# A change to a kernel

A Trainium2 kernel in Tile. Each change is traced through the code before it is run; then its result is given, and at the end why.

## The inputs

From the reference program:

~~~python
D_MODEL = 1024
BATCH = 1
SEQ = 1024
DEPTH = 1
EPS = 1e-6
CHUNK = 64
GLA_HEADS = 4
GLA_DK = 128
GLA_DV = 256
GLA_QK = GLA_HEADS * GLA_DK
GLA_V = GLA_HEADS * GLA_DV
GLA_GATE_RANK = 16
GLA_GATE_TEMP = 16.0
RET_HEADS = 4
RET_DK = 256
RET_DV = 512
RET_QK = RET_HEADS * RET_DK
RET_V = RET_HEADS * RET_DV
ROPE_BASE = 10000.0
IN_SPLITS = (GLA_QK, GLA_QK, GLA_V, GLA_V, GLA_GATE_RANK, RET_QK, RET_QK, RET_V, RET_V, D_MODEL, D_MODEL)
D_IN = sum(IN_SPLITS)
N_GROUPS = 4
EXPERTS_PER_GROUP = 8
N_EXPERTS = N_GROUPS * EXPERTS_PER_GROUP
TOP_K_IN_GROUP = 2
EXPERT_HIDDEN = 512
EXPERT_BLOCK = 128
kernel_name = "hybrid_gla_retnet_hmoe_block"
_drawn_inputs = setup_inputs
def setup_inputs(seed: int = 0) -> dict:
    key = jax.random.key(seed)
    ks = jax.random.split(key, 24)
    f32 = jnp.float32
    def nrm(k, shape, scale):
        return jax.random.normal(k, shape, f32) * scale
    x = jax.random.normal(ks[0], (BATCH, SEQ, D_MODEL), f32)
    offsets = jax.random.randint(ks[1], (BATCH, 1), 0, 512)
    positions = (jnp.arange(SEQ, dtype=jnp.int32)[None, :] + offsets).astype(jnp.int32)
    return {
        "x": x,
        "positions": positions,
        "norm_mix_w": 1.0 + nrm(ks[2], (DEPTH, D_MODEL), 0.02),
        "w_in": nrm(ks[3], (DEPTH, D_MODEL, D_IN), D_MODEL ** -0.5),
        "gla_gk_up": nrm(ks[4], (DEPTH, GLA_GATE_RANK, GLA_QK), GLA_GATE_RANK ** -0.5),
        "gla_gk_bias": nrm(ks[5], (DEPTH, GLA_QK), 0.1),
        "gla_norm_w": 1.0 + nrm(ks[6], (DEPTH, GLA_DV), 0.02),
        "w_branch_gla": nrm(ks[7], (DEPTH, GLA_V, D_MODEL), GLA_V ** -0.5),
        "ret_norm_w": 1.0 + nrm(ks[8], (DEPTH, RET_V), 0.02),
        "w_branch_ret": nrm(ks[9], (DEPTH, RET_V, D_MODEL), RET_V ** -0.5),
        "w_out": nrm(ks[10], (DEPTH, D_MODEL, D_MODEL), D_MODEL ** -0.5),
        "norm_ffn_w": 1.0 + nrm(ks[11], (DEPTH, D_MODEL), 0.02),
        "router_group_w": nrm(ks[12], (DEPTH, D_MODEL, N_GROUPS), D_MODEL ** -0.5),
        "router_group_b": nrm(ks[13], (DEPTH, N_GROUPS), 0.01),
        "router_expert_w": nrm(ks[14], (DEPTH, N_GROUPS, D_MODEL, EXPERTS_PER_GROUP), D_MODEL ** -0.5),
        "router_expert_b": nrm(ks[15], (DEPTH, N_GROUPS, EXPERTS_PER_GROUP), 0.01),
        "expert_w_gate": nrm(ks[16], (DEPTH, N_EXPERTS, D_MODEL, EXPERT_HIDDEN), D_MODEL ** -0.5),
        "expert_w_up": nrm(ks[17], (DEPTH, N_EXPERTS, D_MODEL, EXPERT_HIDDEN), D_MODEL ** -0.5),
        "expert_w_down": nrm(ks[18], (DEPTH, N_EXPERTS, EXPERT_HIDDEN, D_MODEL), EXPERT_HIDDEN ** -0.5),
        "norm_final_w": 1.0 + nrm(ks[19], (D_MODEL,), 0.02),
    }
def setup_inputs(seed=0):
    import zlib
    import numpy as np
    out = dict(_drawn_inputs(seed))
    spreads = {}
    factors = {'gla_norm_w': 11.023,
     'ret_norm_w': 13.012,
     'router_group_b': 20.84,
     'router_expert_b': 15.628,
     'norm_final_w': 8.027,
     'norm_ffn_w': 3.246}
    for name, (base, spread) in spreads.items():
        noise = np.random.default_rng([zlib.crc32(name.encode()), seed]).standard_normal(out[name].shape)
        drawn = base * np.exp(spread * noise) if base else spread * noise
        out[name] = __import__('jax').numpy.asarray(drawn.astype(out[name].dtype))
    for name, factor in factors.items():
        out[name] = (out[name] * factor).astype(out[name].dtype)
    return out
~~~

## The kernel

This version passes the check below. Parts that the changes do not touch are left out, as marked.

~~~python
import numpy as np
import concourse.bass as bass
import concourse.tile as tile
from concourse import mybir
from concourse.bass import ds
import concourse._compat as _compat
def _warn_once_fixed(msg, *args, **kwargs):
    kwargs.pop("level", None)
_compat.warn_once_per_call_stack = _warn_once_fixed
_compat.log.warn_once_per_call_stack = _warn_once_fixed
bass.log.warn_once_per_call_stack = _warn_once_fixed
F32 = mybir.dt.float32
F32R = mybir.dt.float32r
BF16 = mybir.dt.bfloat16
I32 = mybir.dt.int32
AF = mybir.ActivationFunctionType
OP = mybir.AluOpType
AX = mybir.AxisListType
EPS = 1e-6
D = 1024
SEQ = 1024
HALF = 512
NEXP = 32
OFF_GQ, OFF_GK, OFF_GV, OFF_GG, OFF_GD = 0, 512, 1024, 2048, 3072
OFF_RQ, OFF_RK, OFF_RV, OFF_RG = 3088, 4112, 5136, 7184
OFF_MA, OFF_MB = 9232, 10256
GUARD = -60.0
BIG = 3.0e38
NSLOT = 36
NRAW = 2
_COLS = {}
_W = 0
# ... lines 33 to 36 left out
CONST_W = _W
def _const_table():
    t = np.zeros((128, CONST_W), np.float32)
    def put(name, a):
        o, w = _COLS[name]
        t[:, o:o + w] = np.asarray(a, np.float64).reshape(128, w).astype(np.float32)
# ... lines 43 to 45 left out
    put("strict", p[:, None] < p[None, :])
    put("iota", np.broadcast_to(p[None, :], (128, 128)))
    put("reset", np.broadcast_to((np.arange(512) % 128 != 0)[None, :], (128, 512)))
    g = 1.0 - 2.0 ** (-5.0 - np.arange(4))
    i = p[:, None, None] + 128 * np.arange(4)[None, None, :]
# ... lines 51 to 54 left out
    t[:, _COLS["theta"][0]] = np.float32(1.0) / (10000.0 ** ramp.astype(np.float64)).astype(np.float32)
    put("desc", np.broadcast_to(8 - np.arange(8), (128, 8)))
    dest = p[:, None, None] + 128 * np.arange(8)[None, :, None] + 0 * np.arange(2)[None, None, :]
    put("desth", dest // 32)
    put("destl", dest % 32)
    return t
TWO_PI = (6.283203125, -1.7818063497543335e-05, 2.430840251310684e-10)
PI = float(np.float32(np.pi))
def hybrid_block(tc, a, out, dbg=None):
    nc = tc.nc
    ACT, DVE, PE, POOL, SP = nc.scalar, nc.vector, nc.tensor, nc.gpsimd, nc.sync
    w_in = a["w_in"][0].rearrange("(k p) n -> p k n", p=128)
    w_bg = a["w_branch_gla"][0].rearrange("(k p) n -> p k n", p=128)
    w_br = a["w_branch_ret"][0].rearrange("(k p) n -> p k n", p=128)
    w_out = a["w_out"][0].rearrange("(k p) n -> p k n", p=128)
    x_t = a["x"][0].rearrange("(t p) d -> p t d", p=128)
    out_t = out[0].rearrange("(t p) d -> p t d", p=128)
    u2_d = tc.dram_tile([SEQ, D], F32, name="u2_d")
    h_d = tc.dram_tile([SEQ, D], F32, name="h_d")
    st_d = tc.dram_tile([4, 128, 2, 512], F32, name="st_d")
    sm_d = [tc.dram_tile([128, 8, HALF], F32, name=f"sm{i}_d") for i in range(2)]
    ma_d = tc.dram_tile([128, 8, HALF], F32, name="ma_d")
    vt_d = tc.dram_tile([1024, HALF], F32, name="vt_d")
    of_d = tc.dram_tile([HALF, 1024], F32, name="of_d")
    sf_d = tc.dram_tile([128, 4, 256], F32, name="sf_d")
    ix_d = tc.dram_tile([2, 128, NEXP], I32, name="ix_d")
    import contextlib
    top = contextlib.ExitStack()
    consts = top.enter_context(tc.tile_pool(name="consts", bufs=1))
    psum = top.enter_context(tc.tile_pool(name="psum", bufs=8, space=bass.MemoryType.PSUM))
    wraw = top.enter_context(tc.tile_pool(name="wraw", bufs=2))
    wsp = top.enter_context(tc.tile_pool(name="wsp", bufs=2))
    small = top.enter_context(tc.tile_pool(name="small", bufs=2))
    def bank(shape=(128, 512), dt=F32):
        return psum.tile(list(shape), dt, name="bank", tag="bank")
    ct = consts.tile([128, CONST_W], F32, name="ct")
    SP.dma_start(ct, a["consts"])
    def C(name):
        o, w = _COLS[name]
        return ct[:, o:o + w]
    ident, mask = C("ident"), C("mask")
    gneg = C("gneg").rearrange("p (h t) -> p h t", h=4)
# ... lines 97 to 100 left out
    def column(name, src, n):
        t = consts.tile([128, n], F32, name=name)
        SP.dma_start(t, src.rearrange("(n p) -> p n", p=128), allow_small_descriptors=True) if False else \
            SP.dma_start(t, src.rearrange("(n p) -> p n", p=128))
        return t
    def spread(name, src, n):
        t = consts.tile([128, n], F32, name=name)
        SP.dma_start(t, bass.AP(tensor=src.tensor, offset=src.offset, ap=[[0, 128], [1, n]]))
        return t
    nmix = column("nmix", a["norm_mix_w"][0], 8)
    gnw = column("gnw", a["gla_norm_w"][0], 2)
# ... lines 112 to 114 left out
    gku = consts.tile([16, 512], F32, name="gku")
    SP.dma_start(gku, a["gla_gk_up"][0])
    wr = consts.tile([128, 8, 36], F32, name="wr")
    SP.dma_start(wr[:, :, 0:4], a["router_group_w"][0].rearrange("(k p) n -> p k n", p=128))
    for g in range(4):
        SP.dma_start(wr[:, :, 4 + 8 * g:12 + 8 * g], a["router_expert_w"][0, g].rearrange("(k p) n -> p k n", p=128))
    rb = consts.tile([128, 36], F32, name="rb")
    t_ = a["router_group_b"]
    SP.dma_start(rb[:, 0:4], bass.AP(tensor=t_.tensor, offset=t_.offset, ap=[[0, 128], [1, 4]]))
    t_ = a["router_expert_b"]
    SP.dma_start(rb[:, 4:36], bass.AP(tensor=t_.tensor, offset=t_.offset, ap=[[0, 128], [1, 32]]))
    strict_b = consts.tile([128, 128], BF16, name="strict_b")
    DVE.tensor_copy(strict_b, C("strict"))
    ones_b = consts.tile([128, 128], BF16, name="ones_b")
    DVE.memset(ones_b, 1.0)
    s_gla = consts.tile([128, 4, 256], F32, name="s_gla")
    E_all = consts.tile([128, 2, 8, 32], F32, name="E_all")
    rk_all = consts.tile([128, 8, 2], F32, name="rk_all")
    bv = consts.tile([128, 8, 2, 6, 32], BF16, name="bv")
    vals = consts.tile([128, 8, 2, 6], BF16, name="vals")
# ... lines 135 to 137 left out
    base = consts.tile([128, 32], F32, name="base")
    DVE.memset(base, 0.0)
    flag_i = consts.tile([1, 2], I32, name="flag_i")
    def rsqrt(dst, src, n):
        t = small.tile([128, 16], I32, name="rs_i", tag="rs_i")[:, :n]
        y = small.tile([128, 16], F32, name="rs_y", tag="rs_y")[:, :n]
        b = small.tile([128, 16], F32, name="rs_b", tag="rs_b")[:, :n]
        DVE.tensor_scalar(t, src.bitcast(I32), 1, None, op0=OP.logical_shift_right)
        DVE.tensor_scalar(y.bitcast(I32), t, -1, 0x5f3759df, op0=OP.mult, op1=OP.add)
        for i in range(3):
            DVE.tensor_mul(b, y, y)
            DVE.scalar_tensor_tensor(b, b, -0.5, src, op0=OP.mult, op1=OP.mult)
            DVE.scalar_tensor_tensor(dst if i == 2 else y, b, 1.5, y, op0=OP.add, op1=OP.mult)
    def split(hi, lo, src, scale=None):
        if scale is None:
            ACT.copy(hi, src)
            DVE.tensor_sub(lo, src, hi.bitcast(F32))
        else:
            ACT.activation(hi, src, AF.Copy, scale=scale)
            DVE.scalar_tensor_tensor(lo, src, scale, hi.bitcast(F32), op0=OP.mult, op1=OP.subtract)
    class Acc:
        def __init__(self, ps, n):
            self.ps, self.n, self.i = ps, n, 0
        def add(self, lh, ll, rh, rl):
            for l, r in ((lh, rh), (lh, rl), (ll, rh)):
                PE.matmul(self.ps, l, r, start=self.i == 0, stop=self.i == 3 * self.n - 1)
                self.i += 1
    def load_w(src, kt, n, swap=False):
        raw = wraw.tile([128, kt, n], F32, name="w_raw", tag="w_raw")
        SP.dma_start(raw, src)
        if swap:
            hi = wsp.tile([128, kt, 2, n // 2], F32R, name="w_hi", tag="w_hi")
            lo = wsp.tile([128, kt, 2, n // 2], F32R, name="w_lo", tag="w_lo")
            r = raw.rearrange("p k (i two) -> p k two i", two=2)
            for t in range(2):
                split(hi[:, :, t, :], lo[:, :, t, :], r[:, :, t, :])
            hi, lo = (z.rearrange("p k two i -> p k (two i)") for z in (hi, lo))
        else:
            hi = wsp.tile([128, kt, n], F32R, name="w_hi", tag="w_hi")
            lo = wsp.tile([128, kt, n], F32R, name="w_lo", tag="w_lo")
            h = kt // 2
            for s in (slice(0, h), slice(h, kt)):
                split(hi[:, s], lo[:, s], raw[:, s])
        return hi, lo
    ypool = top.enter_context(tc.tile_pool(name="ypool", bufs=8))
    mixers = contextlib.ExitStack()
    upool = mixers.enter_context(tc.tile_pool(name="upool", bufs=1))
    trig = mixers.enter_context(tc.tile_pool(name="trig", bufs=1))
    cur = [mixers.enter_context(tc.tile_pool(name="slots", bufs=NSLOT))]
    def slot(shape=(128, 512), dt=F32):
        return cur[0].tile(list(shape), dt, name="slot", tag="slot")
    def sq_sum(dst, src, cols):
        j = small.tile([128, 512], BF16, name="junk", tag="junk")[:, :cols]
        ACT.activation(j, src, AF.Square, accum_out=dst)
    def rms_rows(rows):
        s2 = small.tile([128, 4, 2], F32, name="s2")
        ss = small.tile([128, 16], F32, name="ss")
        rstd = small.tile([128, 16], F32, name="rstd")
        for t in range(4):
            for c in range(2):
                sq_sum(s2[:, t, c:c + 1], rows[t][c], 512)
        DVE.tensor_add(ss[:, :4], s2[:, :, 0], s2[:, :, 1])
        DVE.tensor_scalar(ss[:, :4], ss[:, :4], 1.0 / D, EPS, op0=OP.mult, op1=OP.add)
        rsqrt(rstd[:, :4], ss[:, :4], 4)
        return rstd
    class Half:
        def __init__(self, half):
            self.half, self.tok0 = half, HALF * half
            self.x = x_t[:, 4 * half:4 * half + 4, :]
        def load_x(self):
            self.xn = [[slot(), slot()] for t in range(4)]
            for t in range(4):
                for c in range(2):
                    SP.dma_start(self.xn[t][c], self.x[:, t, 512 * c:512 * c + 512])
        def norm_x(self):
            xn = self.xn
            rstd = rms_rows(xn)
            for t in range(4):
                for c in range(2):
                    DVE.tensor_scalar(xn[t][c], xn[t][c], rstd[:, t:t + 1], None, op0=OP.mult)
        def turn_x(self):
            self.uh, self.ul = [], []
            for k in range(8):
                ps = bank()
                for t in range(4):
                    PE.transpose(ps[:, 128 * t:128 * t + 128], self.xn[t][k // 4][:, 128 * (k % 4):128 * (k % 4) + 128], ident)
                hi = upool.tile([128, HALF], F32R, name=f"uh{k}")
                lo = upool.tile([128, HALF], F32R, name=f"ul{k}")
                split(hi, lo, ps, nmix[:, k:k + 1])
                self.uh.append(hi)
                self.ul.append(lo)
        def feat(self, w, c0):
            ps = bank()
            acc = Acc(ps, 8)
            for k in range(8):
                acc.add(w[0][:, k, c0:c0 + 128], w[1][:, k, c0:c0 + 128], self.uh[k], self.ul[k])
            return ps
        def toks(self, w, part, accs):
            if part == 0:
                accs[:] = [Acc(bank(), 8) for t in range(4)]
            for t in range(4):
                for k in range(4):
                    s = slice(128 * t, 128 * t + 128)
                    accs[t].add(self.uh[4 * part + k][:, s], self.ul[4 * part + k][:, s], w[0][:, k, :], w[1][:, k, :])
        def gate(self, w, i, c):
            for j in range(2):
                ps = self.feat(w, 128 * j)
                s = slot()
                ACT.activation(s, ps, AF.Sigmoid)
                SP.dma_start(sm_d[i][:, 2 * c + j, :], s)
        def decay_in(self, w):
            ps = self.feat(w, 0)
            self.gd = slot((16, 512))
            ACT.copy(self.gd, ps[0:16, :])
        def decays(self):
            self.la, self.ep, self.en = [], [], []
            mn = small.tile([128, 4], F32, name="mn")
            self.el = small.tile([128, 4, 4], F32, name="el")
            es = []
            for h in range(4):
                ps = bank()
                PE.matmul(ps, gku[:, 128 * h:128 * h + 128], self.gd, start=True, stop=True)
                l = slot()
                e = slot()
                DVE.tensor_scalar(l, ps, gkb[:, h:h + 1], 0.0, op0=OP.add, op1=OP.min)
                ACT.activation(e, ps, AF.Abs, bias=gkb[:, h:h + 1])
                self.la.append(l)
                es.append(e)
            for h in range(4):
                ACT.activation(es[h], es[h], AF.Exp, scale=-1.0)
                ACT.activation(es[h], es[h], AF.Ln, bias=1.0)
                DVE.tensor_sub(self.la[h], self.la[h], es[h])
                cum = es[h]
                DVE.tensor_tensor_scan(cum, C("reset"), self.la[h], 0.0, op0=OP.mult, op1=OP.add)
                DVE.tensor_reduce(mn[:, h:h + 1], cum.rearrange("p (c i) -> p c i", c=4)[:, :, 127], axis=AX.X, op=OP.min)
                p_, n_ = slot(), cum
                ACT.activation(p_, cum, AF.Exp, scale=1.0 / 16)
                ACT.activation(n_, cum, AF.Exp, scale=-1.0 / 16)
                DVE.tensor_copy(self.el[:, h, :], p_.rearrange("p (c i) -> p c i", c=4)[:, :, 127])
                self.ep.append(p_)
                self.en.append(n_)
            mn1 = small.tile([128, 1], F32, name="mn1")
            DVE.tensor_reduce(mn1, mn, axis=AX.X, op=OP.min)
            ps = bank()
            PE.transpose(ps[0:1, 0:128], mn1, ident)
            mn2 = small.tile([1, 2], F32, name="mn2")
            DVE.tensor_reduce(mn2[:, 0:1], ps[0:1, 0:128], axis=AX.X, op=OP.min)
            DVE.tensor_scalar(mn2[:, 1:2], mn2[:, 0:1], 16.0 * GUARD, None, op0=OP.is_lt)
            DVE.tensor_copy(flag_i[:, self.half:self.half + 1], mn2[:, 1:2])
        def gla_q(self, w, pair):
            self.qt = []
            for j in range(2):
                ps = self.feat(w, 128 * j)
                q = self.ep[2 * pair + j]
                DVE.scalar_tensor_tensor(q, ps, 128.0 ** -0.5, q, op0=OP.mult, op1=OP.mult)
                self.qt.append(q)
        def gla_k(self, w, pair):
            self.kt = []
            for j in range(2):
                ps = self.feat(w, 128 * j)
                k = self.en[2 * pair + j]
                DVE.tensor_mul(k, ps, k)
                self.kt.append(k)
        def gla_v(self, w, part):
            if part == 0:
                self.accs = []
            self.toks(w, part, self.accs)
            if part == 1:
                self.v = []
                for t in range(4):
                    s = slot((128, 2, 256))
                    ACT.copy(s.rearrange("p j d -> p (j d)"), self.accs[t].ps)
                    self.v.append(s)
        def gla_g(self, w, part, pair):
            if part == 0:
                self.accs = []
            self.toks(w, part, self.accs)
            if part == 1:
                self.gg = getattr(self, "gg", {})
                for t in range(4):
                    s = slot((128, 2, 256))
                    ACT.activation(s.rearrange("p j d -> p (j d)"), self.accs[t].ps, AF.Silu)
                    self.gg[pair, t] = s
        def gla_scores(self):
            self.sc, self.kk = [], []
            for j in range(2):
                q, k = self.qt[j], self.kt[j]
                ps = bank((128, 4, 128))
                for c in range(4):
                    PE.matmul(ps[:, c, :], k[:, 128 * c:128 * c + 128], q[:, 128 * c:128 * c + 128], start=True, stop=True)
                sc = slot((128, 4, 128))
                DVE.tensor_mul(sc, ps, mask[:, None, :].broadcast_to([128, 4, 128]))
                ps = bank((128, 4, 128))
                for c in range(4):
                    PE.transpose(ps[:, c, :], k[:, 128 * c:128 * c + 128], ident)
                kk = slot((128, 4, 128))
                ACT.copy(kk, ps)
                self.sc.append(sc)
                self.kk.append(kk)
        def gla_chunk(self, c, pair):
            half = self.half
            first = half == 0 and c == 0
            last = half == 1 and c == 3
            self.og = getattr(self, "og", {})
            po = bank((128, 2, 256))
            so = slot((128, 2, 256))
            self.og[pair, c] = so
            for j in range(2):
                h = 2 * pair + j
                vc = self.v[c][:, j, :]
                PE.matmul(po[:, j, :], self.sc[j][:, c, :], vc, start=True, stop=first)
                if not first:
                    PE.matmul(po[:, j, :], self.qt[j][:, 128 * c:128 * c + 128], s_gla[:, h, :], start=False, stop=True)
                if not last:
                    pu = bank((128, 256))
                    PE.matmul(pu, self.kk[j][:, c, :], vc, start=True, stop=True)
                    el = self.el[:, h, c:c + 1]
                    if first:
                        DVE.tensor_scalar(s_gla[:, h, :], pu, el, None, op0=OP.mult)
                    else:
                        tmp = small.tile([128, 256], F32, name="s_tmp", tag="s_tmp")
                        DVE.tensor_add(tmp, pu, s_gla[:, h, :])
                        DVE.tensor_scalar(s_gla[:, h, :], tmp, el, None, op0=OP.mult)
            ACT.copy(so, po)
        def gla_norm(self, pair):
            ss = small.tile([128, 16], F32, name="ss")[:, :8]
            rstd = small.tile([128, 16], F32, name="rstd")[:, :8]
            for t in range(4):
                for j in range(2):
                    sq_sum(ss[:, 2 * t + j:2 * t + j + 1], self.og[pair, t][:, j, :], 256)
            DVE.tensor_scalar(ss, ss, 1.0 / 256, EPS, op0=OP.mult, op1=OP.add)
            rsqrt(rstd, ss, 8)
            for t in range(4):
                for j in range(2):
                    o = self.og[pair, t][:, j, :]
                    DVE.scalar_tensor_tensor(o, o, rstd[:, 2 * t + j:2 * t + j + 1], self.gg[pair, t][:, j, :],
                                             op0=OP.mult, op1=OP.mult)
        def gla_turn(self, pair):
            if pair == 0:
                self.gh, self.gl = [], []
            for j in range(2):
                for f in range(2):
                    ps = bank()
                    for t in range(4):
                        PE.transpose(ps[:, 128 * t:128 * t + 128], self.og[pair, t][:, j, 128 * f:128 * f + 128], ident)
                    hi, lo = slot(dt=F32R), slot(dt=F32R)
                    split(hi, lo, ps, gnw[:, f:f + 1])
                    self.gh.append(hi)
                    self.gl.append(lo)
        def gla_y(self, w, c):
            for j in range(2):
                s = slot()
                SP.dma_start(s, sm_d[0][:, 2 * c + j, :])
                ps = bank()
                acc = Acc(ps, 8)
                for k in range(8):
                    acc.add(w[0][:, k, 128 * j:128 * j + 128], w[1][:, k, 128 * j:128 * j + 128], self.gh[k], self.gl[k])
                DVE.tensor_mul(s, s, ps)
                SP.dma_start(ma_d[:, 2 * c + j, :], s)
        def angles(self):
            pos_i = slot(dt=I32)
            src = a["positions"]
            SP.dma_start(pos_i, bass.AP(tensor=src.tensor, offset=src.offset + self.tok0, ap=[[0, 128], [1, HALF]]))
            ang, n_, nh, r, nl = slot(), slot(), slot(), slot(), slot()
            DVE.tensor_copy(n_, pos_i)
            DVE.tensor_scalar(ang, n_, C("theta"), None, op0=OP.mult)
            MG = 1.5 * 2.0 ** 23
            DVE.tensor_scalar(n_, ang, 1.0 / (2.0 * np.pi), MG, op0=OP.mult, op1=OP.add)
            DVE.tensor_scalar(n_, n_, MG, None, op0=OP.subtract)
            DVE.tensor_scalar(nh, n_, MG * 2048, None, op0=OP.add)
            DVE.tensor_scalar(nh, nh, MG * 2048, None, op0=OP.subtract)
            DVE.tensor_sub(nl, n_, nh)
            for i, c in enumerate(TWO_PI[:2]):
                DVE.scalar_tensor_tensor(r, nh, -c, ang if i == 0 else r, op0=OP.mult, op1=OP.add)
                DVE.scalar_tensor_tensor(r, nl, -c, r, op0=OP.mult, op1=OP.add)
            DVE.scalar_tensor_tensor(r, n_, -TWO_PI[2], r, op0=OP.mult, op1=OP.add)
            self.sin = trig.tile([128, HALF], F32, name="sin_t")
            self.cos = trig.tile([128, HALF], F32, name="cos_t")
            def wrap(z, tmp):
                DVE.tensor_scalar(tmp, z, PI, -2.0 * np.pi, op0=OP.is_gt, op1=OP.mult)
                DVE.tensor_add(z, z, tmp)
            wrap(r, ang)
            DVE.tensor_scalar(ang, r, -PI, 2.0 * np.pi, op0=OP.is_lt, op1=OP.mult)
            DVE.tensor_add(r, r, ang)
            DVE.tensor_scalar(r, r, PI, -PI, op0=OP.min, op1=OP.max)
# ... lines 423 to 427 left out
        def rotary(self, w):
            pe, po = self.feat(w, 0), self.feat(w, 128)
            res = []
            for p0, p1, op in ((pe, po, OP.subtract), (po, pe, OP.add)):
                t0, t1 = slot(), slot()
                DVE.tensor_mul(t0, p0, self.cos)
                DVE.tensor_mul(t1, p1, self.sin)
                DVE.tensor_tensor(t0, t0, t1, op=op)
                hi, lo = slot(dt=F32R), slot(dt=F32R)
                split(hi, lo, t0)
                res.append((t0, hi, lo))
            return res
        def ret_k(self, w):
            self.kr = self.rotary(w)
        def ret_q(self, w):
            self.qr = self.rotary(w)
        def ret_kturn(self):
            self.kh, self.kl = [], []
            for j2 in range(2):
                ps = bank((128, 2, 256))
                for j in range(2):
                    for two in range(2):
                        c0 = 128 * (2 * j2 + j)
                        PE.transpose(ps[:, j, 128 * two:128 * two + 128], self.kr[two][0][:, c0:c0 + 128], ident)
                hi, lo = slot((128, 2, 256), F32R), slot((128, 2, 256), F32R)
                split(hi, lo, ps)
                self.kh += [hi[:, 0], hi[:, 1]]
                self.kl += [lo[:, 0], lo[:, 1]]
        def ret_scores(self):
            self.ph, self.pl = [], []
            for j in range(4):
# ... lines 459 to 467 left out
                dg = small.tile([128, 128], F32, name="diag", tag="diag")
# ... lines 469 to 474 left out
        def ret_v(self, w, part, h):
            if part == 0:
                self.accs = []
            self.toks(w, part, self.accs)
            if part == 1:
                self.vh = [slot(dt=F32R) for _ in range(4)]
                self.vl = [slot(dt=F32R) for _ in range(4)]
                for t in range(4):
                    split(self.vh[t], self.vl[t], self.accs[t].ps, gneg[:, h, t:t + 1])
        def ret_g(self, w, part, h):
            if part == 0:
                self.accs = []
            self.toks(w, part, self.accs)
            if part == 1:
                self.sg = [slot() for _ in range(4)]
                for t in range(4):
                    ACT.activation(self.sg[t], self.accs[t].ps, AF.Silu)
# ... lines 492 to 512 left out
        def ret_hand(self):
            o = {k: getattr(self, k) for k in ("qr", "ph", "pl", "vh", "vl", "sg")}
            if self.half:
                o["sh"], o["sl"] = self.sh, self.sl
            self.o = o
        def ret_out(self, h):
            o = self.o
            mv = small.tile([128, 4, 2], F32, name="mv")
            for i in range(4):
# ... lines 522 to 531 left out
                bs = small.tile([128, 6], F32, name="bs", tag="bs")
# ... lines 533 to 535 left out
            rstd = small.tile([128, 16], F32, name="rstd")
            vv = small.tile([128, 16], F32, name="ss")
# ... lines 538 to 543 left out
        def ret_turn(self, h):
            sg = self.o["sg"]
            self.oh, self.ol = [], []
            for f in range(4):
                ps = bank()
                for t in range(4):
                    PE.transpose(ps[:, 128 * t:128 * t + 128], sg[t][:, 128 * f:128 * f + 128], ident)
                hi, lo = slot(dt=F32R), slot(dt=F32R)
                split(hi, lo, ps, rnw[:, 4 * h + f:4 * h + f + 1])
                self.oh.append(hi)
                self.ol.append(lo)
        def ret_y(self, w, h, c):
            if h == 0 and c == 0:
                self.yb = [ypool.tile([128, HALF], F32, name="yb", tag="yb") for f in range(8)]
# ... lines 558 to 568 left out
        def merge(self):
            self.mh, self.ml = [], []
            for f in range(8):
                s, m = slot(), slot()
                SP.dma_start(m, ma_d[:, f, :])
                SP.dma_start(s, sm_d[1][:, f, :])
                DVE.tensor_mul(s, s, self.yb[f])
                DVE.tensor_add(s, s, m)
                hi, lo = slot(dt=F32R), slot(dt=F32R)
                split(hi, lo, s)
                self.mh.append(hi)
                self.ml.append(lo)
        def load_h(self):
            self.ht = [[slot(), slot()] for t in range(4)]
            for c in range(2):
                for t in range(4):
                    SP.dma_start(self.ht[t][c], self.x[:, t, 512 * c:512 * c + 512])
        def project(self, w, c, part):
            if part == 0:
                self.accs_h = [Acc(bank(), 8) for t in range(4)]
            for t in range(4):
                s = slice(128 * t, 128 * t + 128)
                for k in range(4):
                    self.accs_h[t].add(self.mh[4 * part + k][:, s], self.ml[4 * part + k][:, s], w[0][:, k, :], w[1][:, k, :])
                if part == 1:
                    h = self.ht[t][c]
                    DVE.tensor_add(h, h, self.accs_h[t].ps)
                    SP.dma_start(h_d[self.tok0 + 128 * t:self.tok0 + 128 * t + 128, 512 * c:512 * c + 512], h)
        def turn_h(self, c):
            if c == 0:
                self.pl_ = bank((36, 512))
            for k in range(4 * c, 4 * c + 4):
                ps = bank()
                for t in range(4):
                    PE.transpose(ps[:, 128 * t:128 * t + 128], self.ht[t][c][:, 128 * (k % 4):128 * (k % 4) + 128], ident)
                s = slot()
                ACT.activation(s, ps, AF.Copy, scale=nffn[:, k:k + 1])
                PE.matmul(self.pl_, wr[:, k, :], s, start=k == 0, stop=k == 7)
        def router(self):
# ... lines 608 to 610 left out
            rsm = rt.enter_context(tc.tile_pool(name="rsm", bufs=1))
# ... lines 612 to 625 left out
            lg = rsm.tile([128, 4, 36], F32, name="lg")
            DVE.tensor_mul(lg, ps, rstd[:, 0:4, None].broadcast_to([128, 4, 36]))
            DVE.tensor_add(lg, lg, rb[:, None, :].broadcast_to([128, 4, 36]))
            def sm_(n, name):
                return rsm.tile([128, 4, n], F32, name=name)
            def col(t):
                return t[:, :, 0]
            def first_max(src, n, name):
                mx, d, km = sm_(1, name + "mx"), sm_(n, name + "d"), sm_(1, name + "km")
                e, oh = sm_(n, name + "e"), sm_(n, name + "oh")
                DVE.tensor_reduce(col(mx), src, axis=AX.X, op=OP.max)
                DVE.tensor_tensor(d, src, mx.broadcast_to([128, 4, n]), op=OP.subtract)
                DVE.tensor_scalar(e, d, 0.0, None, op0=OP.is_equal)
                DVE.tensor_mul(e, e, C("desc")[:, None, 0:n].broadcast_to([128, 4, n]))
                DVE.tensor_reduce(col(km), e, axis=AX.X, op=OP.max)
                DVE.tensor_tensor(oh, e, km.broadcast_to([128, 4, n]), op=OP.is_equal)
                return mx, d, oh
# ... lines 643 to 645 left out
            tmp = rsm.tile([128, 4, 4, 8], F32, name="etmp")
# ... lines 647 to 661 left out
            eb = rsm.tile([128, 4, 32], BF16, name="eb")
            DVE.tensor_add(eb, Ek[0], Ek[1])
            ps = bank((128, 2, 4, 32))
            PE.matmul(ps[:, 0], strict_b, eb, start=True, stop=True)
            PE.matmul(ps[:, 1], ones_b, eb, start=True, stop=True)
            DVE.tensor_reduce(col(gs), ge, axis=AX.X, op=OP.add)
            DVE.reciprocal(gi, gs)
            DVE.tensor_scalar(den, dd, 1.0, None, op0=OP.add)
            DVE.reciprocal(den, den)
            wt = rsm.tile([128, 4, 2], F32, name="wt")
            DVE.tensor_mul(wt[:, :, 0:1], gi, den)
            DVE.tensor_mul(wt[:, :, 1:2], wt[:, :, 0:1], dd)
            pt = vals[:, 4 * half:4 * half + 4]
            for i in range(3):
                DVE.tensor_copy(pt[:, :, :, i], wt)
# ... lines 677 to 679 left out
            for t in range(4):
                DVE.tensor_add(rk[:, t, :], ps[:, 0, t, :], base)
                DVE.tensor_add(base, base, ps[:, 1, t, :])
            for kk in range(2):
                tm = sm_(32, "rkt")
                DVE.tensor_mul(tm, rk, Ek[kk])
                DVE.tensor_reduce(rk_all[:, 4 * half:4 * half + 4, kk], tm, axis=AX.X, op=OP.add)
                for i in range(6):
                    src = vals[:, 4 * half:4 * half + 4, kk, i:i + 1]
                    DVE.tensor_mul(bv[:, 4 * half:4 * half + 4, kk, i, :], Ek[kk], src.broadcast_to([128, 4, 32]))
            rt.close()
    H = [Half(0), Half(1)]
    prog = []
    def add(fn, *args, spec=None):
        prog.append((spec, fn, args))
    def s256(off, swap=False):
        return (w_in[:, :, off:off + 256], 8, 256, swap)
    def s512(w, off, part):
        return (w[:, 4 * part:4 * part + 4, off:off + 512], 4, 512, False)
    def seq(z):
        d = {}
        def put(name, fn, *args, spec=None):
            d.setdefault(name, []).append((spec, fn, args))
        put("x", z.load_x)
        put("norm", z.norm_x)
        put("turn", z.turn_x)
        put("dec", z.decay_in, spec=(w_in[:, :, OFF_GD:OFF_GD + 128], 8, 128, False))
        put("decays", z.decays)
        for i, off in enumerate((OFF_MA, OFF_MB)):
            for c in range(4):
                put(f"gate{4 * i + c}", z.gate, i, c, spec=s256(off + 256 * c))
        for p in range(2):
            put(f"gq{p}", z.gla_q, p, spec=s256(OFF_GQ + 256 * p))
            put(f"gk{p}", z.gla_k, p, spec=s256(OFF_GK + 256 * p))
            for part in range(2):
                put(f"gv{p}", z.gla_v, part, spec=s512(w_in, OFF_GV + 512 * p, part))
                put(f"gg{p}", z.gla_g, part, p, spec=s512(w_in, OFF_GG + 512 * p, part))
            put(f"gs{p}", z.gla_scores)
            for c in range(4):
                put(f"gc{p}{c}", z.gla_chunk, c, p)
        for p in range(2):
            put(f"gn{p}", z.gla_norm, p)
            put(f"gt{p}", z.gla_turn, p)
        for c in range(4):
            put(f"gy{c}", z.gla_y, c, spec=(w_bg[:, :, 256 * c:256 * c + 256], 8, 256, False))
        put("ang", z.angles)
        for h in range(4):
            put(f"rk{h}", z.ret_k, spec=s256(OFF_RK + 256 * h, True))
            put(f"rq{h}", z.ret_q, spec=s256(OFF_RQ + 256 * h, True))
            for part in range(2):
                put(f"rv{h}{part}", z.ret_v, part, h, spec=s512(w_in, OFF_RV + 512 * h, part))
                put(f"rg{h}{part}", z.ret_g, part, h, spec=s512(w_in, OFF_RG + 512 * h, part))
            put(f"rkt{h}", z.ret_kturn)
            put(f"rs{h}", z.ret_scores)
            put(f"rst{h}", z.ret_state, h)
            put(f"rst{h}", z.ret_hand)
            put(f"ro{h}", z.ret_out, h)
            put(f"rt{h}", z.ret_turn, h)
            for c in range(2):
                put(f"ry{h}{c}", z.ret_y, h, c, spec=(w_br[:, 4 * h:4 * h + 4, 512 * c:512 * c + 512], 4, 512, False))
        put("merge", z.merge)
        put("lh", z.load_h)
        for c in range(2):
            for part in range(2):
                put(f"wo{c}{part}", z.project, c, part, spec=s512(w_out, 512 * c, part))
            put(f"th{c}", z.turn_h, c)
        put("route", z.router)
        return d
    S = [seq(z) for z in H]
    def do(half, *names):
        for n in names:
            prog.extend(S[half][n])
    def middle(half):
        do(half, "gq0", "gk0", "gv0", "gs0", "gc00", "gg0", "gc01", "gc02", "gc03", "gn0", "gq1", "gk1", "gt0", "gv1", "gs1",
           "gc10", "gg1", "gc11", "gc12", "gc13", "gn1", "rk0", "gt1", "gy0", "gy1", "gy2", "gy3", "rq0")
        if half == 0:
            do(half, "rv00", "rkt0", "rv01", "rs0", "rg00", "rg01", "rst0")
        else:
            do(half, "rv00", "rv01", "rs0", "rg00", "rg01", "rst0")
        for h in range(1, 4):
            p = h - 1
            do(half, f"rk{h}", f"ro{p}", f"rq{h}", f"rt{p}", f"rv{h}0", f"rv{h}1", f"ry{p}0", f"ry{p}1")
            if half == 0:
                do(half, f"rkt{h}")
            do(half, f"rs{h}", f"rg{h}0", f"rg{h}1", f"rst{h}")
    do(0, "x", "norm", "turn", "dec", "gate0", "decays", "gate1", "gate2", "gate3", "ang", "gate4", "gate5", "gate6", "gate7")
    middle(0)
    do(1, "x", "norm")
    do(0, "ro3")
    do(1, "turn")
    do(0, "rt3")
    do(1, "dec", "gate0")
    do(0, "ry30", "ry31", "merge", "lh")
    do(1, "gate1")
    do(0, "wo00", "wo01", "th0")
    do(1, "gate2")
    do(0, "wo10", "wo11", "th1")
    do(1, "gate3", "gate4")
    do(0, "route")
    do(1, "decays", "gate5", "ang", "gate6", "gate7")
    middle(1)
    do(1, "ro3", "rt3", "ry30", "ry31")
    n_mix = len(prog)
    do(1, "merge", "lh", "wo00", "wo01", "th0", "wo10", "wo11", "th1", "route")
    slabs = [i for i, (spec, _, _) in enumerate(prog) if spec]
    ready = {}
    ahead = 0
    for i, (spec, fn, args) in enumerate(prog):
        if i == n_mix:
            mixers.close()
            late = contextlib.ExitStack()
            mraw = top.enter_context(tc.tile_pool(name="mraw", bufs=5))
            mk = top.enter_context(tc.tile_pool(name="mk", bufs=1))
            cur[0] = late.enter_context(tc.tile_pool(name="slots2", bufs=26))
        nxt = [j for j in slabs if j >= i][:2 if spec else 1]
        for j in nxt:
            if j not in ready:
                ready[j] = load_w(*prog[j][0])
        if spec:
            fn(ready.pop(i), *args)
        else:
            fn(*args)
    late.close()
    moe = contextlib.ExitStack()
    mp = moe.enter_context(tc.tile_pool(name="mp", bufs=2))
    mraw2 = moe.enter_context(tc.tile_pool(name="mraw2", bufs=NRAW))
    def slot_lists(gix, swt):
        ps = bank((128, 6, 32))
        for t in range(8):
            for kk in range(2):
                av = mp.tile([128, 128], BF16, name="av")
                DVE.tensor_scalar(av, C("iota"), rk_all[:, t, kk:kk + 1], None, op0=OP.is_equal)
                i = 2 * t + kk
                PE.matmul(ps, av, bv[:, t, kk], start=i == 0, stop=i == 15)
        d0 = mp.tile([128, 32], F32, name="d0")
        DVE.tensor_scalar(d0, ps[:, 5, :], -4096.0, 4096.0, op0=OP.mult, op1=OP.add)
        DVE.scalar_tensor_tensor(d0, ps[:, 3, :], 32.0, d0, op0=OP.mult, op1=OP.add)
        DVE.tensor_add(gix, ps[:, 4, :], d0)
        DVE.tensor_copy(d0, ps[:, 2, :])
        DVE.tensor_add(d0, ps[:, 1, :], d0)
        DVE.tensor_add(swt, ps[:, 0, :], d0)
    count = [0]
    def raw_tile(shape):
        i = count[0] % (7 + NRAW)
        count[0] += 1
        if i < 2:
            return wraw.tile(shape, F32, name="m_raw", tag="w_raw")
        return (mraw if i < 7 else mraw2).tile(shape, F32, name="m_raw", tag="m_raw")
    def dsplit(raw):
        shape = list(raw.shape)
        hi = wsp.tile(shape, F32R, name="m_hi", tag="w_hi")
        lo = wsp.tile(shape, F32R, name="m_lo", tag="w_lo")
        n = shape[1] // 2
        for s in (slice(0, n), slice(n, 2 * n)):
            split(hi[:, s], lo[:, s], raw[:, s])
        return hi, lo
    def expert(wg, wu, wd, xg, gi, wt):
        POOL.indirect_dma_start(out=xg, out_offset=None, in_=u2_d[:, :],
                                in_offset=bass.IndirectOffsetOnAxis(ap=gi, axis=0),
                                bounds_check=SEQ - 1, oob_is_err=False)
        xh = mp.tile([128, 8, 128], F32R, name="xh")
        xl = mp.tile([128, 8, 128], F32R, name="xl")
        xs = xg.rearrange("t (f k) -> t k f", k=8)
        for g in range(2):
            ps = bank((128, 4, 128))
            for k in range(4):
                PE.transpose(ps[:, k, :], xs[:, 4 * g + k, :], ident)
            split(xh[:, 4 * g:4 * g + 4], xl[:, 4 * g:4 * g + 4], ps)
        accs = [Acc(bank(), 8), Acc(bank(), 8)]
        for g in range(2):
            for w, acc in zip((wg, wu), accs):
                raw = raw_tile([128, 4, 512])
                SP.dma_start(raw, w.rearrange("(p k) n -> p k n", k=8)[:, 4 * g:4 * g + 4, :])
                hi, lo = dsplit(raw)
                for k in range(4):
                    acc.add(xh[:, 4 * g + k, :], xl[:, 4 * g + k, :], hi[:, k, :], lo[:, k, :])
        sl_ = mp.tile([128, 512], F32, name="sl")
        ACT.activation(sl_, accs[0].ps, AF.Silu)
        DVE.tensor_mul(sl_, sl_, accs[1].ps)
        ps = bank((128, 4, 128))
        hs = sl_.rearrange("t (f k) -> t k f", k=4)
        for k in range(4):
            PE.transpose(ps[:, k, :], hs[:, k, :], ident)
        hh = mp.tile([128, 4, 128], F32R, name="hh")
        hl = mp.tile([128, 4, 128], F32R, name="hl")
        split(hh, hl, ps)
        accs = [Acc(bank(), 4), Acc(bank(), 4)]
        for g in range(2):
            raw = raw_tile([128, 2, 1024])
            SP.dma_start(raw, wd.rearrange("(p k) n -> p k n", k=4)[:, 2 * g:2 * g + 2, :])
            hi, lo = dsplit(raw)
            for n in range(2):
                for k in range(2):
                    s = slice(512 * n, 512 * n + 512)
                    accs[n].add(hh[:, 2 * g + k, :], hl[:, 2 * g + k, :], hi[:, k, s], lo[:, k, s])
        ys = mp.tile([128, D], F32, name="ys")
        for n in range(2):
            ACT.activation(ys[:, 512 * n:512 * n + 512], accs[n].ps, AF.Copy, scale=wt)
        POOL.indirect_dma_start(out=h_d[:, :], out_offset=bass.IndirectOffsetOnAxis(ap=gi, axis=0), in_=ys,
                                in_offset=None, bounds_check=SEQ - 1, oob_is_err=False, compute_op=OP.add)
    count = [0]
    xgs = []
    for i in range(3):
        t = mk.tile([128, D], F32, name=f"xg{i}")
        POOL.memset(t, 0.0)
        xgs.append(t)
    gix = mk.tile([128, 32], I32, name="gix")
    swt = mk.tile([128, 32], F32, name="swt")
    slot_lists(gix, swt)
    for e in range(NEXP):
        expert(a["expert_w_gate"][0, e], a["expert_w_up"][0, e], a["expert_w_down"][0, e], xgs[e % 3],
               gix[:, e:e + 1], swt[:, e:e + 1])
    fw = mk.tile([128, D], F32, name="fw")
    src = a["norm_final_w"]
    SP.dma_start(fw, bass.AP(tensor=src.tensor, offset=src.offset, ap=[[0, 128], [1, D]]))
    for t in range(8):
        z = raw_tile([128, D])
        SP.dma_start(z, h_d[128 * t:128 * t + 128, :])
        ss = small.tile([128, 16], F32, name="ss")
        rstd = small.tile([128, 16], F32, name="rstd")
        s2 = small.tile([128, 4, 2], F32, name="s2")
        for c in range(2):
            sq_sum(s2[:, 0, c:c + 1], z[:, 512 * c:512 * c + 512], 512)
        DVE.tensor_add(ss[:, 0:1], s2[:, 0, 0:1], s2[:, 0, 1:2])
        DVE.tensor_scalar(ss[:, 0:1], ss[:, 0:1], 1.0 / D, EPS, op0=OP.mult, op1=OP.add)
        rsqrt(rstd[:, 0:1], ss[:, 0:1], 1)
        DVE.scalar_tensor_tensor(z, z, rstd[:, 0:1], fw, op0=OP.mult, op1=OP.mult)
        SP.dma_start(out_t[:, t, :], z)
    moe.close()
    top.close()
_INS = ["x", "positions", "norm_mix_w", "w_in", "gla_gk_up", "gla_gk_bias", "gla_norm_w", "w_branch_gla", "ret_norm_w",
        "w_branch_ret", "w_out", "norm_ffn_w", "router_group_w", "router_group_b", "router_expert_w", "router_expert_b",
        "expert_w_gate", "expert_w_up", "expert_w_down", "norm_final_w"]
def kernel(**inputs):
    import concourse.bacc as bacc
    from concourse.bass_utils import run_bass_kernel_spmd
    nc = bacc.Bacc("TRN2", target_bir_lowering=False, num_devices=1)
    arrays, a = {}, {}
    for name in _INS + ["consts"]:
        v = _const_table() if name == "consts" else np.ascontiguousarray(inputs[name])
        arrays[f"in_{name}_dram"] = v
        a[name] = nc.dram_tensor(f"in_{name}_dram", v.shape, mybir.dt.from_np(v.dtype), kind="ExternalInput").ap()
    out = nc.dram_tensor("out_0_dram", (1, SEQ, D), F32, kind="ExternalOutput").ap()
    with tile.TileContext(nc) as tc:
        hybrid_block(tc, a, out)
    r = run_bass_kernel_spmd(nc, [arrays], core_ids=[0])
    return r.results[0]["out_0_dram"]
~~~

## The check

Each version is built for the chip and then run in the instruction-level simulator with its race detector on. The run must end, and the outputs must be finite and agree with the reference within bounds. A version can fail by a data race, a semaphore race, a deadlock, NaN or inf, wrong values, a read of memory that it has not written, or a refusal by the build. The simulator fills memory that was never written with NaN and refuses most reads of bytes that still belong to an earlier tile. Tile gives a tile its slot at its first write; tiles of one tag take their slots in the order in which the code first writes them, while other ready work may be reordered; a deadlock over slots is found when the kernel is built.

## Change 1, to the kernel above

~~~diff
--- before.py
+++ after.py
@@ -76,8 +76,10 @@
     ma_d = tc.dram_tile([128, 8, HALF], F32, name="ma_d")
     vt_d = tc.dram_tile([1024, HALF], F32, name="vt_d")
     of_d = tc.dram_tile([HALF, 1024], F32, name="of_d")
-    sf_d = tc.dram_tile([128, 4, 256], F32, name="sf_d")
-    ix_d = tc.dram_tile([2, 128, NEXP], I32, name="ix_d")
+    sf_d = [tc.dram_tile([128, 4, 256], F32, name=f"sf{i}_d") for i in range(2)]
+    la_d = tc.dram_tile([128, 4, HALF], F32, name="la_d")
+    ix_d = tc.dram_tile([128, NEXP], I32, name="ix_d")
+    iw_d = tc.dram_tile([128, NEXP], F32, name="iw_d")
     import contextlib
     top = contextlib.ExitStack()
     consts = top.enter_context(tc.tile_pool(name="consts", bufs=1))
@@ -267,12 +269,14 @@
                 ACT.activation(es[h], es[h], AF.Exp, scale=-1.0)
                 ACT.activation(es[h], es[h], AF.Ln, bias=1.0)
                 DVE.tensor_sub(self.la[h], self.la[h], es[h])
+                SP.dma_start(la_d[:, h, :], self.la[h])
                 cum = es[h]
                 DVE.tensor_tensor_scan(cum, C("reset"), self.la[h], 0.0, op0=OP.mult, op1=OP.add)
                 DVE.tensor_reduce(mn[:, h:h + 1], cum.rearrange("p (c i) -> p c i", c=4)[:, :, 127], axis=AX.X, op=OP.min)
                 p_, n_ = slot(), cum
                 ACT.activation(p_, cum, AF.Exp, scale=1.0 / 16)
-                ACT.activation(n_, cum, AF.Exp, scale=-1.0 / 16)
+                DVE.tensor_scalar(n_, cum, 16.0 * GUARD, None, op0=OP.max)
+                ACT.activation(n_, n_, AF.Exp, scale=-1.0 / 16)
                 DVE.tensor_copy(self.el[:, h, :], p_.rearrange("p (c i) -> p c i", c=4)[:, :, 127])
                 self.ep.append(p_)
                 self.en.append(n_)
@@ -359,6 +363,59 @@
                         DVE.tensor_add(tmp, pu, s_gla[:, h, :])
                         DVE.tensor_scalar(s_gla[:, h, :], tmp, el, None, op0=OP.mult)
             ACT.copy(so, po)
+        def gla_exact(self):
+            half = self.half
+            flag = nc.values_load(flag_i[0:1, half:half + 1], min_val=0, max_val=1)
+            with tc.If(flag > 0):
+                ones = small.tile([128, 1], F32, name="ones_f")
+                DVE.memset(ones, 1.0)
+                def room(dt=F32):
+                    return ypool.tile([128, HALF], dt, name="yb", tag="yb")
+                def feats(c0):
+                    ps = bank()
+                    for k in range(8):
+                        w, u = room(), room()
+                        SP.dma_start(w[:, :128], w_in[:, k, c0:c0 + 128])
+                        DVE.tensor_add(u, self.uh[k].bitcast(F32), self.ul[k].bitcast(F32))
+                        PE.matmul(ps, w[:, :128], u, start=k == 0, stop=k == 7)
+                    return ps
+                for h in range(4):
+                    q, k, al = room(), room(), room()
+                    ACT.mul(q, feats(OFF_GQ + 128 * h), 128.0 ** -0.5)
+                    ACT.copy(k, feats(OFF_GK + 128 * h))
+                    SP.dma_start(al, la_d[:, h, :])
+                    ACT.activation(al, al, AF.Exp, scale=1.0 / 16)
+                    for j in range(2):
+                        v = room()
+                        ACT.copy(v, feats(OFF_GV + 256 * h + 128 * j))
+                        SP.dma_start(vt_d[256 * h + 128 * j:256 * h + 128 * j + 128, :], v)
+                    n = 8
+                    with tc.For_i(0, 256, n) as i:
+                        s0 = small.tile([128, n], F32, name="s0")
+                        if half:
+                            SP.dma_start(s0, sf_d[0][:, h, ds(i, n)])
+                        else:
+                            DVE.memset(s0, 0.0)
+                        s1 = small.tile([128, n], F32, name="s1")
+                        ps = bank((128, 4, n))
+                        for u in range(n):
+                            vb, kv = room(), room()
+                            SP.dma_start(vb, vt_d[ds(i + (256 * h + u), 1), :].broadcast_to([128, HALF]))
+                            DVE.tensor_mul(kv, k, vb)
+                            DVE.tensor_tensor_scan(vb, al, kv, s0[:, u:u + 1], op0=OP.mult, op1=OP.add)
+                            DVE.tensor_copy(s1[:, u:u + 1], vb[:, HALF - 1:HALF])
+                            DVE.tensor_mul(kv, vb, q)
+                            for t in range(4):
+                                PE.matmul(ps[:, t, u:u + 1], kv[:, 128 * t:128 * t + 128], ones, start=True, stop=True)
+                        ob = small.tile([128, 4, n], F32, name="ob")
+                        ACT.copy(ob, ps)
+                        SP.dma_start(of_d.rearrange("(t p) d -> p t d", p=128)[:, :, ds(i + 256 * h, n)], ob)
+                        SP.dma_start(sf_d[1][:, h, ds(i, n)], s1)
+                for (pair, t), o in self.og.items():
+                    SP.dma_start(o.rearrange("p j d -> p (j d)"), of_d[128 * t:128 * t + 128, 512 * pair:512 * pair + 512])
+                SP.dma_start(s_gla, sf_d[1])
+            if half == 0:
+                SP.dma_start(sf_d[0], s_gla)
         def gla_norm(self, pair):
             ss = small.tile([128, 16], F32, name="ss")[:, :8]
             rstd = small.tile([128, 16], F32, name="rstd")[:, :8]
@@ -717,6 +774,7 @@
             put(f"gs{p}", z.gla_scores)
             for c in range(4):
                 put(f"gc{p}{c}", z.gla_chunk, c, p)
+        put("gx", z.gla_exact)
         for p in range(2):
             put(f"gn{p}", z.gla_norm, p)
             put(f"gt{p}", z.gla_turn, p)
@@ -750,8 +808,8 @@
         for n in names:
             prog.extend(S[half][n])
     def middle(half):
-        do(half, "gq0", "gk0", "gv0", "gs0", "gc00", "gg0", "gc01", "gc02", "gc03", "gn0", "gq1", "gk1", "gt0", "gv1", "gs1",
-           "gc10", "gg1", "gc11", "gc12", "gc13", "gn1", "rk0", "gt1", "gy0", "gy1", "gy2", "gy3", "rq0")
+        do(half, "gq0", "gk0", "gv0", "gs0", "gc00", "gg0", "gc01", "gc02", "gc03", "gq1", "gk1", "gv1", "gs1",
+           "gc10", "gg1", "gc11", "gc12", "gc13", "gx", "gn0", "gn1", "rk0", "gt0", "gt1", "gy0", "gy1", "gy2", "gy3", "rq0")
         if half == 0:
             do(half, "rv00", "rkt0", "rv01", "rs0", "rg00", "rg01", "rst0")
         else:
@@ -889,6 +947,35 @@
     for e in range(NEXP):
         expert(a["expert_w_gate"][0, e], a["expert_w_up"][0, e], a["expert_w_down"][0, e], xgs[e % 3],
                gix[:, e:e + 1], swt[:, e:e + 1])
+    cf = mp.tile([1, 32], F32, name="cf")
+    ci = mk.tile([1, 32], I32, name="ci")
+    nb_f = mp.tile([1, 1], F32, name="nb_f")
+    nb_i = mk.tile([1, 1], I32, name="nb_i")
+    DVE.tensor_copy(cf, base[0:1, :])
+    DVE.tensor_reduce(nb_f, cf, axis=AX.X, op=OP.max)
+    DVE.tensor_scalar(nb_f, nb_f, -1.0, None, op0=OP.add)
+    DVE.tensor_copy(nb_i, nb_f)
+    DVE.tensor_scalar(nb_i, nb_i, 7, None, op0=OP.arith_shift_right)
+    nb = nc.values_load(nb_i[0:1, 0:1], min_val=0, max_val=7)
+    with tc.If(nb > 0):
+        with tc.For_i(0, nb, 1):
+            DVE.tensor_scalar(rk_all, rk_all, -128.0, None, op0=OP.add)
+            DVE.tensor_scalar(base, base, -128.0, None, op0=OP.add)
+            DVE.tensor_scalar(cf, base[0:1, :], 0.0, None, op0=OP.max)
+            DVE.tensor_copy(ci, cf)
+            slot_lists(gix, swt)
+            SP.dma_start(ix_d, gix)
+            SP.dma_start(iw_d, swt)
+            with tc.For_i(0, NEXP, 1) as e:
+                left = nc.values_load(ci[0:1, ds(e, 1)], min_val=0, max_val=SEQ)
+                with tc.If(left > 0):
+                    gi = mp.tile([128, 1], I32, name="gi")
+                    wi = mp.tile([128, 1], F32, name="wi")
+                    SP.dma_start(gi, ix_d[:, ds(e, 1)])
+                    SP.dma_start(wi, iw_d[:, ds(e, 1)])
+                    expert(a["expert_w_gate"][0, ds(e, 1)].rearrange("o k n -> (o k) n"),
+                           a["expert_w_up"][0, ds(e, 1)].rearrange("o k n -> (o k) n"),
+                           a["expert_w_down"][0, ds(e, 1)].rearrange("o k n -> (o k) n"), xgs[0], gi, wi)
     fw = mk.tile([128, D], F32, name="fw")
     src = a["norm_final_w"]
     SP.dma_start(fw, bass.AP(tensor=src.tensor, offset=src.offset, ap=[[0, 128], [1, D]]))
~~~

### Trace

1. The hunks, in order.
- Hunk 1: `sf_d` becomes two DRAM tiles [128,4,256]; new `la_d`, `iw_d`; `ix_d` becomes [128,32].
- Hunk 2 (`decays`): `la[h]` is stored to `la_d`; `n_` (alias of `cum`) is clamped on DVE before the Exp.
- Hunk 3: new `gla_exact`, an `If` on `flag_i` with `For_i` loops; it uses tag `yb` (8 bufs), tag `bank`, small tiles, `vt_d`, `of_d`, `sf_d`, `og`, `s_gla`.
- Hunk 4: registers step "gx".
- Hunk 5 (`middle`): "gn0" and "gt0" move behind pair 1's chunks; "gx" comes before "gn0". This touches tag `slot` (NSLOT 36).
- Hunk 6: overflow rounds for experts with more than 128 tokens; touches `base`, `rk_all`, `gix`, `swt`, `ix_d`, `iw_d`, `h_d`.

Deciding lines of router, ret_y, ret_state and angles are partly left out and are not guessed at.

2. Hunk 2. ACT reads `cum` into `p_`, DVE reduces `cum` into `mn`, then DVE overwrites `cum` with `max(cum, -960)`. All three touch one pool tile, so Tile orders the write after both reads. `la[h]` is written by `tensor_sub` just before the store. A 128-token sum of log-sigmoids near -0.8 each is about -100, far above -960, so the clamp changes nothing. For the same reason `mn2[:,0:1] < -960` is false and `flag_i` is 0 in both halves.

3. Does the new order overflow the 36 slots? Count live slots in half 0, assuming release at the last access.
- Entering "gq0": `ep` 4 + `en` 4 = 8.
- "gv0" +4 = 12. "gs0" adds `sc`, `kk` (4) and ends `kt` (2): 14.
- gc00 adds `og`: 15. "gg0" +4: at most 19. gc01 to gc03 +3: at most 22, and by then `v`, `sc`, `kk`, `qt` have ended (10): 12, namely `og0` 4, `gg0` 4, `ep[2:4]`, `en[2:4]`.
- "gv1" 16. "gs1" peaks at 20 and ends at 18. gc10 19, "gg1" at most 23, gc13 at most 26. After the releases 16 remain: `og` 8, `gg` 8.
- "gx" takes no `slot`. "gn0" and "gn1" free `gg`: 8.
- "rk0": `rotary` makes 8, with `t1` short-lived; 6 remain, so 14.
- "gt0" +8 −4 = 18. "gt1" peaks at 26 and ends at 22. `gla_y` adds two short-lived slots per step.

In this stretch, up to `gla_y`, the peak is about 26 of 36. Half 1 has the same shape. Its `x` slots ended at "turn", and half 0's `ht` ends at "route", before `middle(1)`.

4. Does deferring "gn0" and "gt0" read wrong data? `og` and `gg` are keyed by `(pair, t)`, so pair 1 does not overwrite pair 0's entries. `gla_turn(0)` resets `gh`, `gl` and `gla_turn(1)` appends, still in order 0, 1 and before "gy0". The k order for `w_bg` is unchanged.

5. Tag `yb` inside `gla_exact`. Are the eight slots free? At half 0 "gx", `ret_y(h=0)` has not yet run. At half 1 "gx", half 0's `yb` was last read in "merge", issued before `middle(1)`, and half 1's `yb` comes at ry00, later. Inside the block, per head:
- `q` is first written after `feats`, which cycles `w`, `u` pairs, each released by its matmul.
- `q`, `k`, `al` stay live across the `For_i`, which is 3 slots. `vb`, `kv` cycle through the other 5.

For u = 0..7 each pair ends at its fourth matmul, so no allocation waits on a later instruction. PSUM holds nothing long-lived at this point, since the `toks` accumulators were evacuated in "gg1".

6. Operands and bounds in `gla_exact`.
- `ACT.mul` and `ACT.copy` read PSUM and write SBUF, which is legal. The matmuls are plain fp32; `PE.matmul(ps[:, t, u:u+1], ..., ones)` writes one fp32 column with `start=True, stop=True`. The Trainium skill ("PSUM — Partial Sum Buffer") states that such a start clears written-bits but not data, so earlier columns survive.
- `vt_d` row `i + 256*h + u` peaks at 248 + 768 + 7 = 1023 of 1024.
- `of_d` columns peak at 248 + 768 + 8 = 1024, and `sf_d` at 256.
- The broadcast DMA repeats a source row; the Trainium skill ("DMA: Bandwidth & Descriptors") allows a repeated source.

Whether the builder accepts a partition broadcast at a register offset, or slices of tiles as `values_load` sources, the Trainium skill does not say. With flag 0 (step 2) the body is built but skipped.

7. The skipped `If` and its neighbours. `og` and `s_gla` are written both inside and before the block; on the skipped path the chunk results stand. `SP.dma_start(sf_d[0], s_gla)` lies outside the `If`, after gc13 of half 0, where all four heads of `s_gla` have been written (`last` is false in half 0). Half 1's chunks rewrite `s_gla` after that read, an order Tile tracks on the tile. `flag_i[half]` is written in `decays` of the same half, before "gx". `flag_i` had no printed reader before this change; its writer is the `tensor_copy` from `mn2[:,1:2]`.

8. Hunk 6, the count. `base` ends as the per-expert token total, equal on every partition through `ones_b`. There are 2048 assignments over 32 experts, a mean of 64. `nb = (max − 1) >> 7`: 128 gives 0, 129 gives 1, 1024 gives 7, matching `max_val=7`. The printed kernel drops ranks of 128 and above (`av` matches `iota` 0..127 only) and passes, so either no expert exceeds 128 or the loss is within bounds. The first case gives nb = 0 and the block is skipped.

9. If nb = 1: ranks shift by −128, `ci` holds the remainders, and `slot_lists` rewrites `gix`, `swt` after the 32 earlier readers on the same tiles. Empty rows get index 4096, skipped by `bounds_check=SEQ - 1`. `xgs[0]` was fully memset, so skipped rows stay finite. `ix_d` and `iw_d` are written before the inner loop reads column e. The scatter-add indices are unique per expert, and successive accumulates go through the tracked tile `h_d`. `gi` [128,1] is a strided one-element-per-partition load, slow but in bounds.

10. Space. New SBUF tiles are `ones_f`, `s0`, `s1`, `ob` (under 0.5 KiB per partition with two bufs) and `cf`, `ci`, `nb_f`, `nb_i`, `gi`, `wi` (under 1 KiB). The total cannot be formed from the printed lines. `count = [0]` and `raw_tile` continue their rotation inside the loop; each raw tile is released by its `dsplit` within one `expert` call.

11. Weighing. No printed line shows a certain fault. On these inputs the exact GLA path is skipped and the overflow path most likely too, so the executed change is the reorder, the clamp and two stores. The riskiest executed access is the store `sf_d[0] <- s_gla` right after the conditional block, closed by the gc03 and gc13 writes that precede "gx". Remaining risks, ranked: a build refusal of the dynamic constructs (nested `For_i`, register offsets, small space growth), then a slot deadlock across the `If` boundary, which steps 3 and 5 count against. The forecast is a pass.

Verdict before the run: it passes the check (chance of passing: 62 in 100).

### Result

The version passed the check.

## Why change 1 passed

A near version deadlocked:

~~~text
DeadlockException: Deadlock detected!
Tile w_hi_1865 (needed by I-1857, BassTileConditionalBlock from kernel.py::368) is waiting for a slot of tag 'w_hi' (without tag= or offset=, a tile's tag is its name) of pool 'wsp' (bufs=2); only 1 of that tag's slots is held (by w_hi_1730), but this control-flow block can't start until as many are free as its body uses.
If the tiles on a line above must be live at the same time, raise bufs= for their tag or give some of them another tag.
  line 1003, in kernel: with tile.TileContext(nc) as tc:
~~~

From that version to this one (the hunks that bear on the fault; one other is left out):

~~~diff
--- before.py
+++ after.py
@@ -369,17 +370,23 @@
                 ones = small.tile([128, 1], F32, name="ones_f")
                 DVE.memset(ones, 1.0)
+                def room(dt=F32):
+                    return ypool.tile([128, HALF], dt, name="yb", tag="yb")
+                def feats(c0):
+                    ps = bank()
+                    for k in range(8):
+                        w, u = room(), room()
+                        SP.dma_start(w[:, :128], w_in[:, k, c0:c0 + 128])
+                        DVE.tensor_add(u, self.uh[k].bitcast(F32), self.ul[k].bitcast(F32))
+                        PE.matmul(ps, w[:, :128], u, start=k == 0, stop=k == 7)
+                    return ps
                 for h in range(4):
-                    q, k, al = slot(), slot(), slot()
-                    ps = self.feat(load_w(w_in[:, :, OFF_GQ + 128 * h:OFF_GQ + 128 * h + 128], 8, 128), 0)
-                    ACT.mul(q, ps, 128.0 ** -0.5)
-                    ps = self.feat(load_w(w_in[:, :, OFF_GK + 128 * h:OFF_GK + 128 * h + 128], 8, 128), 0)
-                    ACT.copy(k, ps)
+                    q, k, al = room(), room(), room()
+                    ACT.mul(q, feats(OFF_GQ + 128 * h), 128.0 ** -0.5)
+                    ACT.copy(k, feats(OFF_GK + 128 * h))
                     SP.dma_start(al, la_d[:, h, :])
                     ACT.activation(al, al, AF.Exp, scale=1.0 / 16)
-                    w = load_w(w_in[:, :, OFF_GV + 256 * h:OFF_GV + 256 * h + 256], 8, 256)
                     for j in range(2):
-                        ps = self.feat(w, 128 * j)
-                        v = slot()
-                        ACT.copy(v, ps)
+                        v = room()
+                        ACT.copy(v, feats(OFF_GV + 256 * h + 128 * j))
                         SP.dma_start(vt_d[256 * h + 128 * j:256 * h + 128 * j + 128, :], v)
                     n = 8
@@ -393,5 +400,5 @@
                         ps = bank((128, 4, n))
                         for u in range(n):
-                            vb, kv = slot(), slot()
+                            vb, kv = room(), room()
                             SP.dma_start(vb, vt_d[ds(i + (256 * h + u), 1), :].broadcast_to([128, HALF]))
                             DVE.tensor_mul(kv, k, vb)
~~~

The most fragile place is the `tc.If(flag > 0)` block of `gla_exact`. The rule comes from the message: a control-flow block cannot start until as many slots of a tag are free as its body uses for new tiles. This is decided at build time, even if `flag` is 0 when the kernel runs.

The driver loop prefetches: at a step without `spec`, `nxt` holds the next slab. So at "gx" the weights for "rk0" are already requested by `load_w`, and one of the two `w_hi` slots of `wsp` (bufs=2) is held until "rk0", which comes after the block. That tile is likely w_hi_1730. The near version called `load_w` inside the block, three times for each of four heads, so its body wanted the other slot and more, and w_hi_1865 waited for ever. In the printed lines of the kernel before the change, no conditional block stood between a prefetch and its use.

This version keeps `wsp` out of the body. `feats` loads raw fp32 columns into `room()` tiles of tag `yb`, and all eight are free at "gx". Half 0's `yb` is last read in "merge", and half 1's comes at "ry00". No `bank` tile is held across the block either. The move from `slot()` to `room()` also keeps new tiles of tag `slot`, where 16 of 36 slots are live, out of the body; a version with those new tiles still in the body and `load_w` gone was not run, so whether the 20 free slots would have been enough is not shown.

On a chip. No chip run of this version is shown, and a pass in the simulator leaves that open.

The trace in hindsight. Step 11's list of the executed change is incomplete: the count from `base` to `nb_i` at the tail and the `values_load` calls of `flag` and `nb` stand outside both `If` bodies and run as well.

Step 5 decided it by asking whether all eight `yb` slots and the banks are free at "gx". It did not state the entry rule or see the prefetched `w_hi` slot; the verdict held because the body uses no `wsp` tag. Step 9 did not apply that rule to the second `If`, which does use `w_hi`; nothing holds it there.

The result settles the builder doubts of steps 6, 10 and 11. Steps 2 and 8 rested on estimates of the data, and step 8 on left-out router lines. Whether either `If` body ran is not shown, so their values are unconfirmed.

To carry over. When a change adds a `tc.If` block, list every pool tag its body uses and check that, with the tiles held across the block taken off, prefetched weights included, as many slots of each tag are free as the body uses for new tiles. A block skipped at run time must still get its slots when the kernel is built.
